# A change to a kernel

A Trainium2 kernel in Tile for eight cores. Each change is traced through the code before it is run; then its result is given, and at the end why.

## The inputs

From the reference program:

~~~python
D_MODEL = 1024
BATCH = 1
SEQ = 512
DEPTH = 1
GRID_W = 64
CTX_LEN = 256
D_INNER = 2 * D_MODEL
HEAD_DIM = 64
N_HEADS = D_INNER // HEAD_DIM
N_GROUPS = 8
HPG = N_HEADS // N_GROUPS
D_STATE = 128
SSM_CONV = 4
SSM_PAD = (2, 1)
CHUNK = 128
D_CONF = D_MODEL
CONF_KERNEL = 31
CONF_PAD = (CONF_KERNEL // 2, CONF_KERNEL // 2)
EPS = 1e-6
GN = N_GROUPS * D_STATE
X_END = D_INNER
B_END = X_END + GN
C_END = B_END + GN
DT_END = C_END + 2 * N_HEADS
Z_END = DT_END + D_INNER
GLU_END = Z_END + 2 * D_CONF
CG_END = GLU_END + D_CONF
IN_COLS = CG_END + 2 * D_MODEL
kernel_name = 'hybrid_ssd_conformer_prefix_block'
_first_inputs = setup_float32
_narrow_inputs = setup_float32
~~~

The reference program's inputs, by name, type and shape, before any split over the cores:

~~~text
x: bfloat16 [1, 512, 1024]
c: bfloat16 [1, 1024]
ctx: bfloat16 [1, 256, 1024]
c_ctx: bfloat16 [1024]
w_mod: bfloat16 [1, 1024, 3072]
b_mod: bfloat16 [1, 3072]
norm_w: bfloat16 [1, 1024]
w_in: bfloat16 [1, 1024, 11328]
ssm_conv_w: bfloat16 [1, 4, 4096]
ssm_conv_b: bfloat16 [1, 4096]
dt_bias: bfloat16 [1, 2, 32]
a_log: bfloat16 [1, 2, 32]
d_skip: bfloat16 [1, 32]
ssm_norm_w: bfloat16 [1, 2048]
w_out_ssm: bfloat16 [1, 2048, 1024]
conf_conv_w: bfloat16 [1, 31, 1024]
conf_conv_b: bfloat16 [1, 1024]
conf_ln_w: bfloat16 [1, 1024]
conf_ln_b: bfloat16 [1, 1024]
w_out_conf: bfloat16 [1, 1024, 1024]
w_out: bfloat16 [1, 1024, 1024]
final_norm_w: bfloat16 [1024]
~~~

## The kernel

This version passes the check below.

~~~python
from contextlib import ExitStack
import concourse.bass as bass
import concourse.tile as tile
from concourse import mybir
BF = mybir.dt.bfloat16
F32 = mybir.dt.float32
AF = mybir.ActivationFunctionType
ALU = mybir.AluOpType
SH = ("core_a", "core_b", "hbm")
GROUPS = [list(range(8))]
EPS = 1e-6
def input_shard_spec():
    return {
        "x": (None, SH, None),
        "ctx": (None, SH, None),
        "dt_bias": (None, None, SH),
        "a_log": (None, None, SH),
        "d_skip": (None, SH),
        "ssm_norm_w": (None, SH),
        "conf_conv_w": (None, None, SH),
        "conf_conv_b": (None, SH),
        "conf_ln_w": (None, SH),
        "conf_ln_b": (None, SH),
    }
def kernel(tc, ins, outs):
    nc = tc.nc
    V, S, G, T = nc.vector, nc.scalar, nc.gpsimd, nc.tensor
    out = outs[0]
    NS = mybir.DependencyInfo(mybir.DependencyClass.NoSync, mybir.DependencyReason.DATA)
    SY = mybir.DependencyInfo(mybir.DependencyClass.Sync, mybir.DependencyReason.DATA)
    with ExitStack() as st:
        sb = st.enter_context(tc.sbuf_pool(name="sb", bufs=1))
        wk = st.enter_context(tc.sbuf_pool(name="wk", bufs=2))
        dp = st.enter_context(tc.tile_pool(name="dp", bufs=1, space=bass.MemoryType.DRAM))
        psA = st.enter_context(tc.psum_pool(name="psA", bufs=8))
        st.enter_context(tc.manual_schedule())
        def bank(shape, dt=F32):
            return psA.tile(shape, dt, name="pa", tag="a")
        act_set = S.preload_act_table_set
        act = S.activation
        modall = sb.tile([128, 8, 4], F32, name="modall")
        gr = sb.tile([128, 8, 128], BF, name="gr")
        stall = sb.tile([128, 8, 24], F32, name="stall")
        tgA = [sb.tile([128, 8, 64], BF, name=f"tgA{b}") for b in range(2)]
        uA = sb.tile([128, 8, 64], BF, name="uA")
        ynA = [sb.tile([128, 8, 64], BF, name=f"ynA{h}") for h in range(2)]
        fall = [sb.tile([128, 8, 256], BF, name=f"fall{h}") for h in range(2)]
        xcA = sb.tile([128, 8, 256], BF, name="xcA")
        shared = [modall, gr, stall, *tgA, uA, *ynA, *fall, xcA]
        cc = st.enter_context(tc.collective(replica_groups=GROUPS, shared_outs=[t[:] for t in shared], sems=len(shared) + 2))
        xA = fall
        sems = list(cc.sems)
        ALL = dict(repeat="R p f -> S p R f")
        SCAT = dict(rearrange="R p S f -> S p R f")
        def send(dst, src, mode):
            sem = sems.pop(0)
            cc.remote_dma_broadcast_einops(dst[:], src, remote_sem=sem, **mode)
            cc.wait_inc(sem, 16, acquire=[dst[:]])
        PR = sb.tile([16, 128], BF, name="PR")
        PR2 = sb.tile([32, 128], BF, name="PR2")
        S.dma_start(out=PR[0:8, :], in_=ins["c"][0].rearrange("(k p) -> k p", p=128))
        S.dma_start(out=PR[8:16, :], in_=ins["c_ctx"][:].rearrange("(k p) -> k p", p=128))
        xb = sb.tile([96, 1024], BF, name="xb")
        nc.sync.dma_start(out=xb[0:64, :], in_=ins["x"][0])
        nc.sync.dma_start(out=xb[64:96, :], in_=ins["ctx"][0])
        act_set("natural_log_exp_and_others")
        psync = nc.sync.partition_id()
        wmv = ins["w_mod"][0].rearrange("(k p) c -> p k c", p=128)
        wmod = sb.tile([128, 8, 256], BF, name="wmod", tag="tM")
        wmg = sb.tile([128, 8, 128], BF, name="wmg")
        nc.sync.dma_start(out=wmod[:], in_=wmv[:, :, bass.ds(psync * 256, 256)])
        wv = ins["w_in"][0].rearrange("(k p) c -> p k c", p=128)
        wx = sb.tile([128, 8, 256], BF, name="wx", tag="tWX")
        wxv = wv[:, :, bass.ds(psync * 256, 256)]
        nc.sync.dma_start(out=wx[:], in_=wxv)
        ident = sb.tile([128, 128], BF, name="ident")
        G.memset(ident[:], 0.0)
        G.affine_select(out=ident[:], in_=ident[:], compare_op=ALU.not_equal, fill=1.0, base=0,
                        pattern=[[-1, 128]], channel_multiplier=1)
        G.dma_start(out=PR2[0:8, :], in_=ins["norm_w"][0].rearrange("(k p) -> k p", p=128))
        G.dma_start(out=PR2[8:32, :], in_=ins["b_mod"][0].rearrange("(k p) -> k p", p=128))
        ppool = nc.gpsimd.partition_id()
        P2 = sb.tile([64, 128], BF, name="P2")
        CWr = sb.tile([8, 512], BF, name="CWr")
        cw = ins["ssm_conv_w"][0]
        cb = ins["ssm_conv_b"]
        ones = sb.tile([128, 128], BF, name="ones")
        onesf = sb.tile([128, 128], F32, name="onesf")
        eps = sb.tile([128, 1], F32, name="eps")
        V.memset(eps[:], EPS)
        V.memset(ones[:], 1.0)
        V.memset(onesf[:], 1.0)
        inv256 = sb.tile([128, 128], BF, name="inv256")
        V.memset(inv256[:], 1.0 / 256)
        mhalf = sb.tile([128, 8], F32, name="mhalf")
        V.memset(mhalf[:], -0.5)
        RP = sb.tile([128, 2, 4, 776], BF, name="RP", tag="tRP")
        for lo, hi in ((0, 2), (514, 518), (774, 776)):
            V.memset(RP[:, :, :, lo:hi], 0.0)
        pvec = nc.vector.partition_id()
        PC = sb.tile([128, 36], F32, name="PC")
        wcol = sb.tile([128, 4, 8], BF, name="wcol")
        Up = sb.tile([128, 760], BF, name="Up", tag="tUP")
        V.memset(Up[:], 0.0)
        V.memset(wcol[96:128, :, 7:8], 0.0)
        def tri(name, dt, cm, step, op):
            m = sb.tile([128, 128], dt, name=name)
            G.affine_select(out=m[:], in_=(onesf if dt == F32 else ones)[:], compare_op=op, fill=0.0, base=0,
                            pattern=[[step, 128]], channel_multiplier=cm)
            return m
        wu = bank([128, 128])
        def warm(n):
            for _ in range(n):
                T.matmul(wu[:], lhsT=ones[:], rhs=ones[:], start=True, stop=True)
        warm(20)
        pr_ps = bank([128, 128], BF)
        T.transpose(pr_ps[:, 0:16], PR[0:16, :], ident[0:16, 0:16])
        warm(14)
        md_ps = bank([128, 2, 2])
        mod1 = sb.tile([128, 2, 2], F32, name="mod1")
        ms = sb.tile([96, 2], F32, name="ms")
        rstd = sb.tile([96, 1], F32, name="rstd")
        xn = sb.tile([96, 1024], BF, name="xn", tag="tXN")
        jk = sb.tile([96, 1024], BF, name="jk", tag="tJK")
        hT = sb.tile([128, 8, 768], BF, name="hT", tag="tH")
        cT = sb.tile([128, 16], F32, name="cT")
        ce = sb.tile([128, 16], F32, name="ce")
        sc = sb.tile([128, 2, 8], BF, name="sc")
        Ax = sb.tile([128, 2, 8], F32, name="Ax")
        Sx = sb.tile([128, 2, 8], F32, name="Sx")
        PRT = sb.tile([128, 32], F32, name="PRT")
        act(ce[:], pr_ps[:, 0:16], AF.Exp, scale=-1.0)
        act(jk[:, 0:512], xb[:, 0:512], AF.Square, scale=1.0 / 32, accum_out=ms[:, 0:1])
        V.scalar_tensor_tensor(out=jk[:, 512:1024], in0=xb[:, 512:1024], scalar=1.0 / 1024, in1=xb[:, 512:1024],
                               op0=ALU.mult, op1=ALU.mult, accum_out=ms[:, 1:2])
        V.tensor_copy(cT[:], pr_ps[:, 0:16])
        V.tensor_scalar(out=ce[:], in0=ce[:], scalar1=1.0, scalar2=None, op0=ALU.add)
        V.tensor_tensor(out=rstd[:], in0=ms[:, 0:1], in1=ms[:, 1:2], op=ALU.add)
        V.reciprocal(ce[:], ce[:])
        V.tensor_tensor(out=sc[:].rearrange("p a b -> p (a b)"), in0=ce[:], in1=cT[:], op=ALU.mult)
        act(rstd[:], rstd[:], AF.Ln, bias=eps[0:96])
        act(rstd[:], rstd[:], AF.Exp, scale=-0.5)
        V.tensor_scalar(out=xn[:], in0=xb[:], scalar1=rstd[:], scalar2=None, op0=ALU.mult)
        xps = [bank([128, 4, 96], BF) for _ in range(2)]
        for k in range(8):
            T.transpose(xps[k // 4][:, k % 4, :], xn[:, 128 * k:128 * k + 128], ident[0:96, 0:96])
        for b in range(2):
            for k in range(8):
                T.matmul(md_ps[:, b, :], lhsT=wmod[:, k, 128 * b:128 * b + 128], rhs=sc[:, :, k], start=(k == 0), stop=(k == 7))
        T.transpose(pr_ps[:, 16:48], PR2[:], ident[0:32, 0:32])
        xs = [sb.tile([128, 4, 64], BF, name=f"xs{i}") for i in range(2)]
        xc = sb.tile([128, 8, 32], BF, name="xc")
        V.tensor_copy(xs[0][:], xps[0][:, :, 0:64])
        S.copy(xs[1][:], xps[1][:, :, 0:64])
        i_mod1 = V.tensor_copy(mod1[:], md_ps[:])
        send(xA[0], xs[0][:].rearrange("p k t -> p (k t)"), ALL)
        send(modall, mod1[:].rearrange("p a b -> p (a b)"), ALL)
        send(xA[1], xs[1][:].rearrange("p k t -> p (k t)"), ALL)
        V.tensor_copy(xc[:, 0:4], xps[0][:, :, 64:96])
        S.copy(xc[:, 4:8], xps[1][:, :, 64:96])
        send(xcA, xc[:].rearrange("p k t -> p (k t)"), ALL)
        G.dma_start(out=P2[0:31, :], in_=ins["conf_conv_w"][0])
        G.dma_start(out=P2[31:32, :], in_=ins["conf_conv_b"][:, :])
        G.dma_start(out=P2[32:33, :], in_=ins["conf_ln_w"][:, :])
        G.dma_start(out=P2[33:34, :], in_=ins["conf_ln_b"][:, :])
        G.dma_start(out=P2[34:36, :], in_=ins["ssm_norm_w"][0].rearrange("(k p) -> k p", p=128))
        G.dma_start(out=CWr[0:4, 0:256], in_=cw[:, bass.ds(ppool * 256, 256)])
        G.dma_start(out=CWr[4:5, 0:256], in_=cb[:, bass.ds(ppool * 256, 256)])
        for j in range(2):
            G.dma_start(out=CWr[0:4, 256 + 128 * j:384 + 128 * j], in_=cw[:, bass.ds(ppool * 128 + 2048 + 1024 * j, 128)])
            G.dma_start(out=CWr[4:5, 256 + 128 * j:384 + 128 * j], in_=cb[:, bass.ds(ppool * 128 + 2048 + 1024 * j, 128)])
        V.tensor_copy(PRT[:], pr_ps[:, 16:48])
        V.tensor_scalar(out=PRT[:, 16:24], in0=PRT[:, 16:24], scalar1=1.0, scalar2=None, op0=ALU.add)
        mview = modall[:].rearrange("p r (b t) -> p t r b", t=2)
        def mod_coef(j):
            V.tensor_tensor(out=Ax[:, j, :], in0=mview[:, j, 4:8], in1=PRT[:, 16:24], op=ALU.add)
            V.tensor_tensor(out=Sx[:, j, :], in0=mview[:, j, 0:4], in1=PRT[:, 8:16], op=ALU.add)
            V.tensor_tensor(out=Ax[:, j, :], in0=Ax[:, j, :], in1=PRT[:, 0:8], op=ALU.mult)
        def modulate(j, k, eng):
            if j == 0:
                dst = hT[:, k, 0:512].rearrange("p (r t) -> p r t", t=64)
                src = xA[k // 4][:].rearrange("p r (k t) -> p k r t", t=64)[:, k % 4]
            else:
                dst = hT[:, k, 512:768].rearrange("p (r t) -> p r t", t=32)
                src = xcA[:].rearrange("p r (k t) -> p k r t", t=32)[:, k]
            if eng == 0:
                act(dst, src, AF.Identity, bias=Sx[:, j, k:k + 1], scale=Ax[:, j, k:k + 1])
            else:
                V.tensor_scalar(out=dst, in0=src, scalar1=Ax[:, j, k:k + 1], scalar2=Sx[:, j, k:k + 1],
                                op0=ALU.mult, op1=ALU.add)
        mod_coef(0)
        mod_coef(1)
        warm(30)
        px = [bank([128, 512]) for _ in range(2)]
        for k in range(8):
            modulate(0, k, k % 4 != 3)
            for b in range(2):
                T.matmul(px[b][:], lhsT=wx[:, k, 128 * b:128 * b + 128], rhs=hT[:, k, 0:512], start=(k == 0), stop=(k == 7))
        p2_ps = bank([128, 64], BF)
        T.transpose(p2_ps[:, 0:36], P2[0:36, :], ident[0:36, 0:36])
        S.copy(PC[:], p2_ps[:, 0:36])
        for k in range(8):
            modulate(1, k, k % 4 != 3)
        def wload(name, base, mul, n):
            w = sb.tile([128, 8, n], BF, name=name, tag="t" + name.upper())
            src = wv[:, :, bass.ds(psync * mul + base, n)] if mul else wv[:, :, base:base + n]
            return w, nc.sync.dma_start(out=w[:], in_=src)
        wq = [sb.tile([128, 2, 8, 128], BF, name=f"wq{i}", tag=f"tQ{i}") for i in range(2)]
        wgb, wga, wB, wC = (wq[i][:, j] for i in range(2) for j in range(2))
        def qload(w, base):
            gated.append(nc.sync.dma_start(out=w, in_=wv[:, :, bass.ds(psync * 128 + base, 128)]))
        gated = []
        wdt, g = wload("wdt", 4096, 0, 64)
        gated.append(g)
        qload(wgb, 7232)
        small = sb.tile([128, 20], BF, name="small")
        gated.append(nc.sync.dma_start(out=small[:, 0:8], in_=ins["dt_bias"][0].rearrange("a b -> (a b)").partition_broadcast(128)))
        gated.append(nc.sync.dma_start(out=small[:, 8:16], in_=ins["a_log"][0].rearrange("a b -> (a b)").partition_broadcast(128)))
        qload(wga, 6208)
        qload(wB, 2048)
        qload(wC, 3072)
        wcg, g = wload("wcg", 8256, 128, 128)
        gated.append(g)
        for g in gated:
            tc.add_manual_dep(g.ins, i_mod1.ins.name, SY, reason="weights behind the modulation exchange")
        nc.sync.dma_start(out=wmg[:], in_=wmv[:, :, bass.ds(psync * 128 + 2048, 128)])
        wz, _ = wload("wz", 4160, 256, 256)
        wgt, _ = wload("wgt", 9280, 256, 256)
        Qf = tri("Qf", BF, -1, 1, ALU.is_ge)
        Qb = tri("Qb", BF, 1, -1, ALU.is_ge)
        Pf = tri("Pf", BF, 1, -1, ALU.is_gt)
        Pb = tri("Pb", BF, -1, 1, ALU.is_gt)
        Qff = tri("Qff", F32, -1, 1, ALU.is_ge)
        Qbf = tri("Qbf", F32, 1, -1, ALU.is_ge)
        G.dma_start(out=small[:, 16:20], in_=ins["d_skip"][0].partition_broadcast(128))
        bmr = sb.tile([128, 128], BF, name="bmr")
        G.dma_start(out=bmr[:], in_=ins["b_mod"][0][bass.ds(ppool * 128 + 2048, 128)].partition_broadcast(128))
        I4 = sb.tile([128, 32], BF, name="I4")
        G.tensor_tensor(out=I4[:], in0=ident[:, 0:32], in1=ident[:, 32:64], op=ALU.add)
        for q in range(2, 4):
            G.tensor_tensor(out=I4[:], in0=I4[:], in1=ident[:, 32 * q:32 * q + 32], op=ALU.add)
        I2 = sb.tile([128, 64], BF, name="I2")
        G.tensor_tensor(out=I2[:], in0=ident[:, 0:64], in1=ident[:, 64:128], op=ALU.add)
        M4 = sb.tile([128, 128], F32, name="M4")
        G.tensor_copy(M4[:].rearrange("p (a b) -> p a b", b=32), I4[:].unsqueeze(1).broadcast_to([128, 4, 32]))
        scb = sb.tile([128, 8, 128], BF, name="scb")
        G.tensor_copy(scb[:], sc[:, 0, :].unsqueeze(2).broadcast_to([128, 8, 128]))
        for q in range(4):
            n = 8 if q < 3 else 7
            for j in range(4):
                G.tensor_copy(wcol[32 * q:32 * q + 32, j, 0:n], PC[32 * j:32 * j + 32, q:31:4])
        WD = sb.tile([128, 32, 32], BF, name="WD")
        G.tensor_tensor(out=WD[:], in0=wcol[:].rearrange("p j m -> p (j m)").unsqueeze(2).broadcast_to([128, 32, 32]),
                        in1=I4[:].unsqueeze(1).broadcast_to([128, 32, 32]), op=ALU.mult)
        def half(ap, h):
            return ap.rearrange("p (s h t) -> p h s t", h=2, t=32)[:, h]
        def dt_mm(c):
            for k in range(8):
                T.matmul(dt_ps[:, c, :], lhsT=hT[:, k, 128 * c:128 * c + 128], rhs=wdt[:, k, :], start=(k == 0), stop=(k == 7))
        def pack(b0, b1, lo, hi):
            for u in range(2):
                p0, q0 = 64 * u, 64 - 64 * u
                nc.sync.dma_start(out=RP[q0:q0 + 64, u, b0:b1, lo:hi - 1], in_=RP[p0:p0 + 64, u, b0:b1, lo + 1:hi])
        def fill(b, lo, p):
            n = p.shape[-1]
            S.copy(RP[0:64, 0, b, lo:lo + n], p[0:64, :])
            V.tensor_copy(RP[64:128, 1, b, lo:lo + n], p[64:128, :])
        def proj(w, col, tok0, n):
            p = bank([128, n])
            for k in range(8):
                T.matmul(p[:], lhsT=w[:, k, col:col + 128], rhs=hT[:, k, tok0:tok0 + n], start=(k == 0), stop=(k == 7))
            return p
        dts = sb.tile([128, 6, 8], F32, name="dts")
        da = sb.tile([128, 6, 8], F32, name="da")
        dtr = sb.tile([128, 6, 8], F32, name="dtr")
        sp = sb.tile([128, 6, 8], F32, name="sp")
        aneg = sb.tile([128, 8], F32, name="aneg")
        def dt_chain(lo, n):
            r = dtr[:, lo:lo + n, :]
            s_ = sp[:, lo:lo + n, :]
            V.tensor_tensor(out=r.rearrange("p c (d r) -> p c d r", d=2),
                            in0=dt_ps[:, lo:lo + n, :].rearrange("p c (d h) -> p c d h", d=2)[:, :, :, bass.ds(pvec * 4, 4)],
                            in1=small[:, 0:8].rearrange("p (d r) -> p d r", d=2).unsqueeze(1).broadcast_to([128, n, 2, 4]), op=ALU.add)
            act(s_, r, AF.Abs)
            act(s_, s_, AF.Exp, scale=-1.0)
            act(s_, s_, AF.Ln, bias=1.0)
        def dt_finish(lo, n):
            r = dtr[:, lo:lo + n, :]
            s_ = sp[:, lo:lo + n, :]
            V.scalar_tensor_tensor(out=dts[:, lo:lo + n, :], in0=r, scalar=0.0, in1=s_, op0=ALU.max, op1=ALU.add)
            V.scalar_tensor_tensor(out=da[:, lo:lo + n, :], in0=dts[:, lo:lo + n, :], scalar=-1.0,
                                   in1=aneg[:].unsqueeze(1).broadcast_to([128, n, 8]), op0=ALU.mult, op1=ALU.mult)
        blocks = ((wx, 0), (wx, 128), (wB, 0), (wC, 0))
        dgc = sb.tile([128, 2, 4, 2, 64], BF, name="dgc", tag="tDG")
        QD = sb.tile([128, 4, 2, 4, 128], BF, name="QD", tag="tGm")
        def qd(c, d):
            for r in range(4):
                if d == 0:
                    V.tensor_scalar(out=QD[:, c, 0, r, :], in0=Qf[:], scalar1=da[:, c, r:r + 1], scalar2=None, op0=ALU.mult)
                else:
                    G.tensor_scalar(out=QD[:, c, 1, r, :], in0=Qb[:], scalar1=da[:, c, 4 + r:5 + r], scalar2=1.0, op0=ALU.mult, op1=ALU.mult)
        dt_ps = bank([128, 6, 64])
        for c in range(6):
            dt_mm(c)
        act(aneg[:], small[:, 8:16], AF.Exp)
        for b in range(2):
            fill(b, 2, px[b])
        pack(0, 2, 0, 516)
        dt_chain(0, 6)
        dt_finish(0, 6)
        for c in range(4):
            qd(c, 1)
        qd(0, 0)
        pb = proj(wgb, 0, 0, 512)
        sg_ = sb.tile([128, 512], F32, name="sg_", tag="tSG")
        qd(1, 0)
        act(sg_[:], pb[:], AF.Abs)
        act(sg_[:], sg_[:], AF.Exp, scale=-1.0)
        act(sg_[:], sg_[:], AF.Ln, bias=1.0)
        V.scalar_tensor_tensor(out=sg_[:], in0=pb[:], scalar=0.0, in1=sg_[:], op0=ALU.min, op1=ALU.subtract)
        act(sg_[:], sg_[:], AF.Exp)
        qd(2, 0)
        pa = proj(wga, 0, 0, 512)
        V.tensor_tensor(out=Up[:, 0:752].rearrange("p (a b) -> p a b", b=94)[:, :, 15:79], in0=pa[:].rearrange("p (a b) -> p a b", b=64),
                        in1=sg_[:].rearrange("p (a b) -> p a b", b=64), op=ALU.mult)
        qd(3, 0)
        R = sb.tile([128, 4, 752], BF, name="R", tag="tR")
        Ud = dp.tile([128, 760], BF, name="Ud")
        nc.sync.dma_start(out=Ud[:], in_=Up[:])
        woc = sb.tile([128, 8, 1024], BF, name="woc")
        wocv = ins["w_out_conf"][0].rearrange("(k p) c -> p k c", p=128)
        nc.sync.dma_start(out=woc[:, 0:2], in_=wocv[:, 0:2])
        for q in range(4):
            nc.sync.dma_start(out=R[32 * q:32 * q + 32], in_=Ud[:, q:q + 752].rearrange("(j c) x -> c j x", j=4))
        CWT = sb.tile([128, 4, 5], F32, name="CWT")
        cw_ps = bank([128, 4, 16], BF)
        for b in range(4):
            T.transpose(cw_ps[:, b, 0:5], CWr[0:5, 128 * b:128 * b + 128], ident[0:5, 0:5])
        S.copy(CWT[:], cw_ps[:, :, 0:5])
        p = proj(wB, 0, 0, 512)
        fill(2, 2, p)
        p = proj(wC, 0, 0, 512)
        fill(3, 2, p)
        pack(2, 4, 0, 516)
        for k in (2, 4):
            nc.sync.dma_start(out=woc[:, k:k + 2], in_=wocv[:, k:k + 2])
        CWP = sb.tile([128, 2, 4, 2], F32, name="CWP")
        G.tensor_copy(CWP[0:64, 0], CWT[0:64, :, 0:4:2])
        G.tensor_copy(CWP[64:128, 0], CWT[0:64, :, 1:4:2])
        G.tensor_copy(CWP[0:64, 1], CWT[64:128, :, 1:4:2])
        G.tensor_copy(CWP[64:128, 1], CWT[64:128, :, 0:4:2])
        for b in (2, 3, 0, 1):
            for u in range(2):
                for j in range(2):
                    G.tensor_scalar(out=dgc[:, u, b, j, :], in0=I2[:], scalar1=CWP[:, u, b, j:j + 1], scalar2=1.0, op0=ALU.mult, op1=ALU.mult)
        G.tensor_scalar(out=bmr[:], in0=bmr[:], scalar1=0.5, scalar2=1.0, op0=ALU.mult, op1=ALU.mult)
        dskc = sb.tile([128, 2], F32, name="dskc")
        for h in range(2):
            G.tensor_copy(dskc[64 * h:64 * h + 64, :], small[64 * h:64 * h + 64, 16 + h:20:2])
        dgs = sb.tile([128, 2, 128], BF, name="dgs")
        for b in range(2):
            G.tensor_scalar(out=dgs[:, b, :], in0=ident[:], scalar1=dskc[:, b:b + 1], scalar2=1.0, op0=ALU.mult, op1=ALU.mult)
        E = sb.tile([128, 4, 512], BF, name="E", tag="tM")
        def seg(c):
            sg = bank([128, 512])
            T.matmul(sg[:], lhsT=Pf[:], rhs=QD[:, c, 0].rearrange("p r l -> p (r l)"), start=True, stop=False)
            T.matmul(sg[:], lhsT=Pb[:], rhs=QD[:, c, 1].rearrange("p r l -> p (r l)"), start=False, stop=True)
            act(E[:, c, :], sg[:], AF.Exp)
        seg(0)
        seg(1)
        for b, (w, col) in enumerate(blocks[:3]):
            p = proj(w, col, 512, 256)
            fill(b, 518, p)
            if b == 0:
                seg(2)
        pack(0, 3, 516, 776)
        wo = sb.tile([128, 8, 1024], BF, name="wo")
        wov = ins["w_out"][0].rearrange("(k p) c -> p k c", p=128)
        wosv = ins["w_out_ssm"][0].rearrange("(k p) c -> p k c", p=128)
        nc.sync.dma_start(out=woc[:, 6:8], in_=wocv[:, 6:8])
        cs = bank([128, 2, 6, 8])
        T.matmul(cs[:, 0], lhsT=onesf[:], rhs=da[:], start=True, stop=True)
        T.matmul(cs[:, 1, :, 0:4], lhsT=Qff[:], rhs=da[:, :, 0:4], start=True, stop=True)
        T.matmul(cs[:, 1, :, 4:8], lhsT=Qbf[:], rhs=da[:, :, 4:8], start=True, stop=True)
        dec = sb.tile([128, 2, 6, 8], F32, name="dec")
        act(dec[:].rearrange("p x a b -> p (x a b)"), cs[:].rearrange("p x a b -> p (x a b)"), AF.Exp)
        csb = sb.tile([128, 2, 6, 8], F32, name="csb")
        V.tensor_copy(csb[:], cs[:])
        we = sb.tile([128, 6, 8], F32, name="we")
        V.tensor_tensor(out=we[:], in0=csb[:, 0], in1=csb[:, 1], op=ALU.subtract)
        V.tensor_tensor(out=we[:, 4, 0:4], in0=we[:, 4, 0:4], in1=csb[:, 0, 5, 0:4], op=ALU.add)
        V.tensor_tensor(out=we[:, 5, 4:8], in0=we[:, 5, 4:8], in1=csb[:, 0, 4, 4:8], op=ALU.add)
        seg(3)
        act(we[:].rearrange("p a b -> p (a b)"), we[:].rearrange("p a b -> p (a b)"), AF.Exp)
        V.tensor_tensor(out=we[:], in0=we[:], in1=dts[:], op=ALU.mult)
        cf = bank([128, 8, 64])
        for m in range(8):
            for j in range(4):
                T.matmul(cf[32 * j:32 * j + 32], lhsT=WD[:, 8 * j + m, :],
                         rhs=R[:, j, :].rearrange("p (a b) -> p a b", b=94)[:, :, 4 * m:4 * m + 64],
                         start=(m == 0), stop=(m == 7), skip_group_check=True)
        uc = sb.tile([128, 512], BF, name="uc")
        act(uc[:], cf[:].rearrange("p a b -> p (a b)"), AF.Identity, bias=PC[:, 31:32])
        gp = bank([128, 128])
        for k in range(8):
            T.matmul(gp[:], lhsT=scb[:, k, :], rhs=wmg[:, k, :], start=(k == 0), stop=(k == 7))
        grow = sb.tile([128, 128], BF, name="grow")
        V.scalar_tensor_tensor(out=grow[:], in0=gp[:], scalar=0.5, in1=bmr[:], op0=ALU.mult, op1=ALU.add)
        send(gr, grow[:], ALL)
        act_set("silu_and_others")
        xsT = sb.tile([128, 4, 768], BF, name="xsT")
        def conv(b, col, tok0, n):
            cv = bank([128, n])
            for j in range(2):
                for u, r_ in enumerate((RP[:, 0], RP[:, 1])):
                    T.matmul(cv[64 * u:64 * u + 64, :], lhsT=dgc[:, u, b, j, :], rhs=r_[:, b, col + 2 * j:col + 2 * j + n],
                             start=(j == 0), stop=(j == 1), skip_group_check=True)
            return act(xsT[:, b, tok0:tok0 + n], cv[:], AF.Silu, bias=CWT[:, b, 4:5])
        conv(2, 0, 0, 512)
        ut = bank([128, 4, 128], BF)
        st6 = sb.tile([128, 4, 6], F32, name="st6")
        for i in range(4):
            T.transpose(ut[:, i, :], uc[:, 128 * i:128 * i + 128], ident[:])
        for i in range(4):
            i_st6 = V.bn_stats(st6[:, i, :], ut[:, i, :])
        send(stall, st6[:].rearrange("p a b -> p (a b)"), ALL)
        i_gate = conv(2, 516, 512, 256)
        flight = [i_gate] * 4
        def paced(g):
            tc.add_manual_dep(g.ins, flight.pop(0).ins.name, SY, reason="paced load")
            flight.append(g)
        for k in range(8):
            paced(nc.sync.dma_start(out=wo[:, k], in_=wov[:, k]))
        fnw = sb.tile([128, 256], BF, name="fnw")
        for q in range(4):
            nc.sync.dma_start(out=fnw[32 * q:32 * q + 32, :], in_=ins["final_norm_w"][256 * q:256 * q + 256].partition_broadcast(32))
        wos = []
        for name, n in (("tN", 6), ("tR", 3), ("tQ0", 1), ("tRP", 6)):
            t = sb.tile([128, n, 1024], BF, name="wos" + name, tag=name)
            wos += [t[:, i] for i in range(n)]
        conv(3, 0, 0, 512)
        for b in range(2):
            conv(b, 516, 512, 256)
        for b in range(2):
            conv(b, 0, 0, 512)
        for k in range(16):
            paced(nc.sync.dma_start(out=wos[k], in_=wosv[:, k]))
        xtk = sb.tile([128, 6, 256], BF, name="xtk")
        Btk = sb.tile([128, 6, 128], BF, name="Btk")
        SM = sb.tile([128, 2, 4, 128], BF, name="SM")
        sz = sb.tile([128, 2, 512], BF, name="sz")
        xw = sb.tile([128, 2, 6, 256], BF, name="xw")
        xd = sb.tile([128, 2, 4, 256], BF, name="xd", tag="tWX")
        hst = sb.tile([128, 2, 4, 256], BF, name="hst")
        Gm = sb.tile([128, 2, 4, 512], BF, name="Gm", tag="tGm")
        def mk_xw(d, c, n=1):
            V.tensor_tensor(out=xw[:, d, c:c + n].rearrange("p c (r q) -> p c r q", q=64),
                            in0=xtk[:, c:c + n].rearrange("p c (r q) -> p c r q", q=64),
                            in1=we[:, c:c + n, 4 * d:4 * d + 4].unsqueeze(3).broadcast_to([128, n, 4, 64]), op=ALU.mult)
        un = sb.tile([128, 4, 128], BF, name="un")
        ub = bank([128, 4, 128], BF)
        bt_ps = bank([128, 6, 128], BF)
        for c in range(6):
            T.transpose(bt_ps[:, c, :], xsT[:, 2, 128 * c:128 * c + 128], ident[:])
        S.copy(Btk[:], bt_ps[:])
        tpc = bank([128, 2, 256], BF)
        for c in range(2):
            for b in range(2):
                T.transpose(tpc[:, c, 128 * b:128 * b + 128], xsT[:, b, 512 + 128 * c:640 + 128 * c], ident[:])
        V.tensor_copy(xtk[:, 4:6, :], tpc[:])
        sT = bank([128, 4, 128])
        for c in range(4):
            T.matmul(sT[:, c, :], lhsT=xsT[:, 2, 128 * c:128 * c + 128], rhs=xsT[:, 3, 128 * c:128 * c + 128], start=True, stop=True)
        for d in range(2):
            mk_xw(d, 4, 2)
        sTc = sb.tile([128, 4, 128], BF, name="sTc")
        S.copy(sTc[:], sT[:])
        tpx = bank([128, 4, 256], BF)
        for c in range(4):
            for b in range(2):
                T.transpose(tpx[:, c, 128 * b:128 * b + 128], xsT[:, b, 128 * c:128 * c + 128], ident[:])
        S.copy(xtk[:, 0:4, :], tpx[:])
        for d in range(2):
            mk_xw(d, (0, 3)[d])
        for d in range(2):
            mk_xw(d, 1, 2)
        def mk_xd(d):
            G.tensor_tensor(out=xd[:, d].rearrange("p c (r q) -> p c r q", q=64),
                            in0=xtk[:, 0:4].rearrange("p c (r q) -> p c r q", q=64),
                            in1=dts[:, 0:4, 4 * d:4 * d + 4].unsqueeze(3).broadcast_to([128, 4, 4, 64]), op=ALU.mult)
        mk_xd(0)
        mvr = sb.tile([128, 4, 2], F32, name="mvr")
        st2 = sb.tile([128, 4, 48], F32, name="st2")
        V.tensor_copy(st2[:].rearrange("p i (r s) -> p i r s", s=6), stall[:].rearrange("p r (i s) -> p i r s", s=6))
        for i in range(4):
            V.bn_aggr(mvr[:, i, :], st2[:, i, :])
        lr = sb.tile([128, 4], F32, name="lr")
        V.tensor_scalar(out=lr[:], in0=mvr[:, :, 1], scalar1=EPS, scalar2=None, op0=ALU.add)
        G.tensor_tensor(out=lr[:], in0=lr[:], in1=mhalf[:, 0:4], op=ALU.pow)
        mk_xd(1)
        p = proj(wz, 0, 0, 512)
        act(sz[:, 0, :], p[:], AF.Silu)
        for d in range(2):
            hp = bank([128, 256])
            T.matmul(hp[:], lhsT=Btk[:, 4, :], rhs=xw[:, d, 4, :], start=True, stop=False)
            T.matmul(hp[:], lhsT=Btk[:, 5, :], rhs=xw[:, d, 5, :], start=False, stop=True)
            S.copy(hst[:, d, (0, 3)[d], :], hp[:])
        def step_mm(n):
            kps = bank([128, 2, 256])
            for d in range(2):
                c = (n, 3 - n)[d]
                T.matmul(kps[:, d, :], lhsT=Btk[:, c, :], rhs=xw[:, d, c, :], start=True, stop=True)
            return kps
        def step_dve(n, kps):
            hm = wk.tile([128, 2, 256], F32, name="hm")
            for d in range(2):
                c = (n, 3 - n)[d]
                V.tensor_tensor(out=hm[:, d].rearrange("p (r q) -> p r q", q=64), in0=hst[:, d, c].rearrange("p (r q) -> p r q", q=64),
                                in1=dec[:, 0, c, 4 * d:4 * d + 4].unsqueeze(2).broadcast_to([128, 4, 64]), op=ALU.mult)
            for d in range(2):
                c = (n, 3 - n)[d]
                nx = (c + 1, c - 1)[d]
                V.tensor_tensor(out=hst[:, d, nx, :], in0=hm[:, d], in1=kps[:, d, :], op=ALU.add)
        nb = sb.tile([128, 4], F32, name="nb")
        V.scalar_tensor_tensor(out=nb[:], in0=mvr[:, :, 0], scalar=-1.0, in1=lr[:], op0=ALU.mult, op1=ALU.mult)
        k0 = step_mm(0)
        p = proj(wz, 128, 0, 512)
        act(sz[:, 1, :], p[:], AF.Silu)
        k1 = step_mm(1)
        k2 = step_mm(2)
        scg = sb.tile([128, 512], BF, name="scg")
        p = proj(wcg, 0, 0, 512)
        act(scg[:], p[:], AF.Silu)
        for i in range(4):
            act(un[:, i, :], ut[:, i, :], AF.Identity, bias=nb[:, i:i + 1], scale=lr[:, i:i + 1])
        for d in range(2):
            V.tensor_tensor(out=SM[:, d], in0=sTc[:], in1=(Qf, Qb)[d][:].unsqueeze(1).broadcast_to([128, 4, 128]), op=ALU.mult)
        step_dve(0, k0)
        step_dve(1, k1)
        step_dve(2, k2)
        def mk_G(c):
            for d in range(2):
                (G if c == 3 else V).tensor_tensor(out=Gm[:, d, c].rearrange("p (r l) -> p r l", r=4), in0=E[:, c].rearrange("p (r l) -> p r l", r=4),
                                in1=SM[:, d, c, :].unsqueeze(1).broadcast_to([128, 4, 128]), op=ALU.mult)
        def scale_wo(eng, k):
            eng.tensor_tensor(out=wo[:, k, :], in0=wo[:, k, :], in1=gr[:].rearrange("p a b -> p (a b)"), op=ALU.mult)
        yo = sb.tile([128, 4, 512], BF, name="yo")
        def yoff(c):
            p = bank([128, 512])
            for d in range(2):
                T.matmul(p[:, 256 * d:256 * d + 256], lhsT=xsT[:, 3, 128 * c:128 * c + 128], rhs=hst[:, d, c, :], start=True, stop=True)
            V.tensor_tensor(out=yo[:, c].rearrange("p (a q) -> p a q", q=64), in0=p[:].rearrange("p (a q) -> p a q", q=64),
                            in1=dec[:, 1, c, :].unsqueeze(2).broadcast_to([128, 8, 64]), op=ALU.mult)
        mk_G(3)
        scale_wo(G, 4)
        for c in range(3):
            mk_G(c)
        tg = sb.tile([128, 2, 512], BF, name="tg")
        def gate(b):
            p = proj(wgt, 128 * b, 0, 512)
            act(tg[:, b, :], p[:], AF.Tanh, scale=0.5)
            send(tgA[b], tg[:, b, :].rearrange("p (s f) -> p s f", s=8), SCAT)
        gate(0)
        scale_wo(G, 5)
        for i in range(4):
            T.transpose(ub[:, i, :], un[:, i, :], ident[:])
        us = sb.tile([128, 512], BF, name="us")
        act(us[:], ub[:].rearrange("p a b -> p (a b)"), AF.Silu, bias=PC[:, 33:34], scale=PC[:, 32:33])
        uf = sb.tile([128, 512], BF, name="uf")
        V.tensor_tensor(out=uf[:], in0=us[:], in1=scg[:], op=ALU.mult)
        send(uA, uf[:].rearrange("p (s f) -> p s f", s=8), SCAT)
        for c in range(4):
            yoff(c)
        gate(1)
        for k in (6, 7):
            scale_wo(G, k)
        act_set("natural_log_exp_and_others")
        def ydiag(y, b):
            for c in range(4):
                for d in range(2):
                    for rr in range(2):
                        r = 2 * b + rr
                        T.matmul(y[64 * rr:64 * rr + 64, 128 * c:128 * c + 128], lhsT=xd[:, d, c, 64 * r:64 * r + 64],
                                 rhs=Gm[:, d, c, 128 * r:128 * r + 128], start=(c == 0 and d == 0), stop=False, skip_group_check=True)
        ys = [bank([128, 512]) for _ in range(2)]
        for b in range(2):
            ydiag(ys[b], b)
        yg = sb.tile([128, 2, 2, 256], BF, name="yg", tag="tXN")
        sq = sb.tile([128, 2, 2, 256], BF, name="sq", tag="tSG")
        gl = sb.tile([128, 2, 256], F32, name="gl", tag="tJK")
        grs = sb.tile([128, 2, 256], BF, name="grs")
        ygw = sb.tile([128, 2, 2, 256], BF, name="ygw", tag="tWCG")
        ynS = [sb.tile([128, 8, 2, 32], BF, name=f"ynS{h}") for h in range(2)]
        def yend(h):
            for b in range(2):
                for c in range(4):
                    for d in range(2):
                        T.matmul(half(ys[b][:, 128 * c:128 * c + 128], h), lhsT=yo[:, c, 256 * d + 128 * b:256 * d + 128 * b + 128],
                                 rhs=half(ident[:], h), start=False, stop=False, skip_group_check=True)
                T.matmul(half(ys[b][:], h), lhsT=dgs[:, b, :], rhs=half(xsT[:, b, 0:512], h), start=False, stop=True, skip_group_check=True)
                V.tensor_tensor(out=yg[:, b, h].rearrange("p (s t) -> p s t", t=32), in0=half(ys[b][:], h), in1=half(sz[:, b], h), op=ALU.mult)
                if b == 1:
                    V.tensor_tensor(out=sq[:, b, h], in0=yg[:, b, h], in1=yg[:, b, h], op=ALU.mult)
                else:
                    act(sq[:, b, h], yg[:, b, h], AF.Square)
            for b in range(2):
                V.tensor_scalar(out=ygw[:, b, h], in0=yg[:, b, h], scalar1=PC[:, 34 + b:35 + b], scalar2=None, op0=ALU.mult)
        def gnorm(h):
            gm = bank([128, 256])
            for b in range(2):
                T.matmul(gm[:], lhsT=inv256[:], rhs=sq[:, b, h], start=(b == 0), stop=(b == 1))
            act(gl[:, h], gm[:], AF.Ln, bias=eps[:])
            act(grs[:, h], gl[:, h], AF.Exp, scale=-0.5)
            V.tensor_tensor(out=ynS[h][:].rearrange("p s b t -> p b s t"), in0=ygw[:, :, h].rearrange("p b (s t) -> p b s t", t=32),
                            in1=grs[:, h].rearrange("p (s t) -> p s t", t=32).unsqueeze(1).broadcast_to([128, 2, 8, 32]), op=ALU.mult)
            send(ynA[h], ynS[h][:].rearrange("p s b t -> p s (b t)"), SCAT)
        def own_mm(p, lhs, rhs, first, last):
            for q in range(4):
                T.matmul(p[32 * q:32 * q + 32, :], lhsT=lhs, rhs=rhs[:, 256 * q:256 * q + 256],
                         start=first, stop=last, skip_group_check=True)
        br = sb.tile([128, 2, 2, 256], BF, name="br", tag="tUP")
        def conf_out(h):
            p = bank([128, 256])
            for r in range(8):
                own_mm(p, uA[:, r, 32 * h:32 * h + 32], woc[:, r, :], r == 0, r == 7)
            S.copy(br[:, 0, h], p[:])
        so = [None, None]
        def ssm_mm(h, lo, hi):
            if lo == 0:
                so[h] = bank([128, 256])
            for r in range(lo, hi):
                for b in range(2):
                    own_mm(so[h], ynA[h][:, r, 32 * b:32 * b + 32], wos[2 * r + b], r == 0 and b == 0, r == 7 and b == 1)
        def ssm_copy(h):
            S.copy(br[:, 1, h], so[h][:])
        m2 = sb.tile([128, 2, 2, 4, 32], BF, name="m2")
        mg = sb.tile([128, 2, 2, 4, 32], BF, name="mg")
        bt = {}
        def back_mm(a, h):
            bt[a, h] = [bank([128, 4, 32], BF) for _ in range(2)]
            for j in range(2):
                T.transpose(bt[a, h][j][:].rearrange("p a b -> p (a b)"), br[:, a, h, 128 * j:128 * j + 128], ident[:])
        def back_dve(a, h):
            for j in range(2):
                dst = (m2, mg)[a][:, h, j]
                g = tgA[j][:, 4 * (1 - a):4 * (1 - a) + 4, 32 * h:32 * h + 32]
                V.scalar_tensor_tensor(out=dst, in0=g, scalar=1.0, in1=bt[a, h][j][:], op0=ALU.add, op1=ALU.mult)
            if a and h == 0:
                V.tensor_tensor(out=mg[:, h], in0=mg[:, h], in1=m2[:, h], op=ALU.add)
        ops = [bank([128, 256]) for _ in range(2)]
        def wout_pre(h):
            for q in range(4):
                T.matmul(ops[h][32 * q:32 * q + 32, :], lhsT=ident[32 * h:32 * h + 32, 32 * h:32 * h + 32], rhs=xb[32 * h:32 * h + 32, 256 * q:256 * q + 256],
                         start=True, stop=False, skip_group_check=True)
        def wout(h, src=mg, js=(0, 1)):
            for j in js:
                for q in range(4):
                    own_mm(ops[h], src[:, h, j, q, :], wo[:, 2 * q + j, :], False, src is mg and j == 1 and q == 3)
        fo = sb.tile([128, 2, 256], BF, name="fo")
        fs = sb.tile([128, 2], F32, name="fs")
        fr = sb.tile([128, 2], F32, name="fr")
        def final_sum(h):
            jj = wk.tile([128, 256], BF, name="jj")
            act(jj[:], ops[h][:], AF.Square, scale=1.0 / 32, accum_out=fs[:, h:h + 1])
        def final(h):
            ft = bank([128, 1])
            T.matmul(ft[:], lhsT=M4[:], rhs=fs[:, h:h + 1], start=True, stop=True)
            act(fr[:, h:h + 1], ft[:], AF.Ln, bias=eps[:])
            act(fr[:, h:h + 1], fr[:, h:h + 1], AF.Exp, scale=-0.5)
            V.scalar_tensor_tensor(out=fo[:, h], in0=ops[h][:], scalar=fr[:, h:h + 1], in1=fnw[:], op0=ALU.mult, op1=ALU.mult)
            send(fall[h], fo[:, h], ALL)
        def store(h):
            dst = out[0].rearrange("(r h t) c -> h t r c", h=2, t=32)[h]
            for q in range(4):
                (nc.sync, (nc.sync, nc.scalar)[h])[q % 2].dma_start(out=dst[:, :, 256 * q:256 * q + 256], in_=fall[h][32 * q:32 * q + 32, :, :])
        yend(0)
        yend(1)
        gnorm(0)
        conf_out(0)
        gnorm(1)
        wout_pre(0)
        wout_pre(1)
        back_mm(0, 0)
        back_dve(0, 0)
        for k in range(4):
            scale_wo(V, k)
        conf_out(1)
        ssm_mm(0, 0, 8)
        ssm_copy(0)
        back_mm(0, 1)
        ssm_mm(1, 0, 2)
        back_mm(1, 0)
        back_dve(1, 0)
        back_dve(0, 1)
        ssm_mm(1, 2, 5)
        wout(0)
        final_sum(0)
        ssm_mm(1, 5, 8)
        ssm_copy(1)
        wout(1, m2, (0,))
        back_mm(1, 1)
        back_dve(1, 1)
        final(0)
        wout(1, m2, (1,))
        wout(1)
        final_sum(1)
        final(1)
        store(0)
        store(1)
~~~

## The check

Each version is built for the chip and then run in the instruction-level simulator with its race detector on. The run must end, and the outputs must be finite and agree with the reference within bounds. A version can fail by a data race, a semaphore race, a deadlock, NaN or inf, wrong values, a read of memory that it has not written, or a refusal by the build. The simulator fills memory that was never written with NaN and refuses most reads of bytes that still belong to an earlier tile. Tile gives a tile its slot at its first write; tiles of one tag take their slots in the order in which the code first writes them, while other ready work may be reordered; a deadlock over slots is found when the kernel is built.

## Change 1, to the kernel above

~~~diff
--- before.py
+++ after.py
@@ -47,8 +47,8 @@
         fall = [sb.tile([128, 8, 256], BF, name=f"fall{h}") for h in range(2)]
         xcA = sb.tile([128, 8, 256], BF, name="xcA")
         shared = [modall, gr, stall, *tgA, uA, *ynA, *fall, xcA]
-        cc = st.enter_context(tc.collective(replica_groups=GROUPS, shared_outs=[t[:] for t in shared], sems=len(shared) + 2))
-        xA = fall
+        cc = st.enter_context(tc.collective(replica_groups=GROUPS, shared_outs=[t[:] for t in shared], sems=len(shared) + 4))
+        xA = [t[:].rearrange("p r f -> p (r f)").rearrange("p (i r f) -> p i r f", i=2, r=8)[:, i] for t in fall for i in range(2)]
         sems = list(cc.sems)
         ALL = dict(repeat="R p f -> S p R f")
         SCAT = dict(rearrange="R p S f -> S p R f")
@@ -59,10 +59,10 @@
         PR = sb.tile([16, 128], BF, name="PR")
         PR2 = sb.tile([32, 128], BF, name="PR2")
         S.dma_start(out=PR[0:8, :], in_=ins["c"][0].rearrange("(k p) -> k p", p=128))
-        S.dma_start(out=PR[8:16, :], in_=ins["c_ctx"][:].rearrange("(k p) -> k p", p=128))
         xb = sb.tile([96, 1024], BF, name="xb")
         nc.sync.dma_start(out=xb[0:64, :], in_=ins["x"][0])
-        nc.sync.dma_start(out=xb[64:96, :], in_=ins["ctx"][0])
+        S.dma_start(out=xb[64:96, :], in_=ins["ctx"][0])
+        S.dma_start(out=PR[8:16, :], in_=ins["c_ctx"][:].rearrange("(k p) -> k p", p=128))
         act_set("natural_log_exp_and_others")
         psync = nc.sync.partition_id()
         wmv = ins["w_mod"][0].rearrange("(k p) c -> p k c", p=128)
@@ -73,6 +73,12 @@
         wx = sb.tile([128, 8, 256], BF, name="wx", tag="tWX")
         wxv = wv[:, :, bass.ds(psync * 256, 256)]
         nc.sync.dma_start(out=wx[:], in_=wxv)
+        P2 = sb.tile([64, 128], BF, name="P2")
+        nc.sync.dma_start(out=P2[0:31, :], in_=ins["conf_conv_w"][0])
+        nc.sync.dma_start(out=P2[31:32, :], in_=ins["conf_conv_b"][:, :])
+        nc.sync.dma_start(out=P2[32:33, :], in_=ins["conf_ln_w"][:, :])
+        nc.sync.dma_start(out=P2[33:34, :], in_=ins["conf_ln_b"][:, :])
+        nc.sync.dma_start(out=P2[34:36, :], in_=ins["ssm_norm_w"][0].rearrange("(k p) -> k p", p=128))
         ident = sb.tile([128, 128], BF, name="ident")
         G.memset(ident[:], 0.0)
         G.affine_select(out=ident[:], in_=ident[:], compare_op=ALU.not_equal, fill=1.0, base=0,
@@ -80,7 +86,6 @@
         G.dma_start(out=PR2[0:8, :], in_=ins["norm_w"][0].rearrange("(k p) -> k p", p=128))
         G.dma_start(out=PR2[8:32, :], in_=ins["b_mod"][0].rearrange("(k p) -> k p", p=128))
         ppool = nc.gpsimd.partition_id()
-        P2 = sb.tile([64, 128], BF, name="P2")
         CWr = sb.tile([8, 512], BF, name="CWr")
         cw = ins["ssm_conv_w"][0]
         cb = ins["ssm_conv_b"]
@@ -129,17 +134,17 @@
         Ax = sb.tile([128, 2, 8], F32, name="Ax")
         Sx = sb.tile([128, 2, 8], F32, name="Sx")
         PRT = sb.tile([128, 32], F32, name="PRT")
+        act(jk[:, 0:512], xb[:, 0:512], AF.Square, scale=1.0 / 32, accum_out=ms[:, 0:1])
         act(ce[:], pr_ps[:, 0:16], AF.Exp, scale=-1.0)
-        act(jk[:, 0:512], xb[:, 0:512], AF.Square, scale=1.0 / 32, accum_out=ms[:, 0:1])
         V.scalar_tensor_tensor(out=jk[:, 512:1024], in0=xb[:, 512:1024], scalar=1.0 / 1024, in1=xb[:, 512:1024],
                                op0=ALU.mult, op1=ALU.mult, accum_out=ms[:, 1:2])
+        V.tensor_tensor(out=rstd[:], in0=ms[:, 0:1], in1=ms[:, 1:2], op=ALU.add)
         V.tensor_copy(cT[:], pr_ps[:, 0:16])
         V.tensor_scalar(out=ce[:], in0=ce[:], scalar1=1.0, scalar2=None, op0=ALU.add)
-        V.tensor_tensor(out=rstd[:], in0=ms[:, 0:1], in1=ms[:, 1:2], op=ALU.add)
+        act(rstd[:], rstd[:], AF.Ln, bias=eps[0:96])
+        act(rstd[:], rstd[:], AF.Exp, scale=-0.5)
         V.reciprocal(ce[:], ce[:])
         V.tensor_tensor(out=sc[:].rearrange("p a b -> p (a b)"), in0=ce[:], in1=cT[:], op=ALU.mult)
-        act(rstd[:], rstd[:], AF.Ln, bias=eps[0:96])
-        act(rstd[:], rstd[:], AF.Exp, scale=-0.5)
         V.tensor_scalar(out=xn[:], in0=xb[:], scalar1=rstd[:], scalar2=None, op0=ALU.mult)
         xps = [bank([128, 4, 96], BF) for _ in range(2)]
         for k in range(8):
@@ -153,17 +158,13 @@
         V.tensor_copy(xs[0][:], xps[0][:, :, 0:64])
         S.copy(xs[1][:], xps[1][:, :, 0:64])
         i_mod1 = V.tensor_copy(mod1[:], md_ps[:])
-        send(xA[0], xs[0][:].rearrange("p k t -> p (k t)"), ALL)
-        send(modall, mod1[:].rearrange("p a b -> p (a b)"), ALL)
-        send(xA[1], xs[1][:].rearrange("p k t -> p (k t)"), ALL)
+        for i in range(4):
+            send(xA[i], xs[i // 2][:, 2 * (i % 2):2 * (i % 2) + 2].rearrange("p k t -> p (k t)"), ALL)
+            if i == 0:
+                send(modall, mod1[:].rearrange("p a b -> p (a b)"), ALL)
         V.tensor_copy(xc[:, 0:4], xps[0][:, :, 64:96])
         S.copy(xc[:, 4:8], xps[1][:, :, 64:96])
         send(xcA, xc[:].rearrange("p k t -> p (k t)"), ALL)
-        G.dma_start(out=P2[0:31, :], in_=ins["conf_conv_w"][0])
-        G.dma_start(out=P2[31:32, :], in_=ins["conf_conv_b"][:, :])
-        G.dma_start(out=P2[32:33, :], in_=ins["conf_ln_w"][:, :])
-        G.dma_start(out=P2[33:34, :], in_=ins["conf_ln_b"][:, :])
-        G.dma_start(out=P2[34:36, :], in_=ins["ssm_norm_w"][0].rearrange("(k p) -> k p", p=128))
         G.dma_start(out=CWr[0:4, 0:256], in_=cw[:, bass.ds(ppool * 256, 256)])
         G.dma_start(out=CWr[4:5, 0:256], in_=cb[:, bass.ds(ppool * 256, 256)])
         for j in range(2):
@@ -179,7 +180,7 @@
         def modulate(j, k, eng):
             if j == 0:
                 dst = hT[:, k, 0:512].rearrange("p (r t) -> p r t", t=64)
-                src = xA[k // 4][:].rearrange("p r (k t) -> p k r t", t=64)[:, k % 4]
+                src = xA[k // 2].rearrange("p r (k t) -> p k r t", t=64)[:, k % 2]
             else:
                 dst = hT[:, k, 512:768].rearrange("p (r t) -> p r t", t=32)
                 src = xcA[:].rearrange("p r (k t) -> p k r t", t=32)[:, k]
@@ -189,18 +190,15 @@
                 V.tensor_scalar(out=dst, in0=src, scalar1=Ax[:, j, k:k + 1], scalar2=Sx[:, j, k:k + 1],
                                 op0=ALU.mult, op1=ALU.add)
         mod_coef(0)
-        mod_coef(1)
-        warm(30)
+        warm(40)
         px = [bank([128, 512]) for _ in range(2)]
         for k in range(8):
             modulate(0, k, k % 4 != 3)
             for b in range(2):
                 T.matmul(px[b][:], lhsT=wx[:, k, 128 * b:128 * b + 128], rhs=hT[:, k, 0:512], start=(k == 0), stop=(k == 7))
-        p2_ps = bank([128, 64], BF)
-        T.transpose(p2_ps[:, 0:36], P2[0:36, :], ident[0:36, 0:36])
-        S.copy(PC[:], p2_ps[:, 0:36])
+        mod_coef(1)
         for k in range(8):
-            modulate(1, k, k % 4 != 3)
+            modulate(1, k, 1)
         def wload(name, base, mul, n):
             w = sb.tile([128, 8, n], BF, name=name, tag="t" + name.upper())
             src = wv[:, :, bass.ds(psync * mul + base, n)] if mul else wv[:, :, base:base + n]
@@ -303,6 +301,9 @@
         for c in range(6):
             dt_mm(c)
         act(aneg[:], small[:, 8:16], AF.Exp)
+        p2_ps = bank([128, 64], BF)
+        T.transpose(p2_ps[:, 0:36], P2[0:36, :], ident[0:36, 0:36])
+        S.copy(PC[:], p2_ps[:, 0:36])
         for b in range(2):
             fill(b, 2, px[b])
         pack(0, 2, 0, 516)
~~~

### Trace

1. The hunks in order.
 - Hunk 1: `sems` goes from `len(shared) + 2` to `+ 4`, and `xA` becomes four views over `fall[0]` and `fall[1]`.
 - Hunk 2: the `ctx` load of `xb[64:96]` and the `c_ctx` load of `PR[8:16]` are both on the scalar queue, in that order.
 - Hunks 3 and 4: `P2` is declared earlier, and its five loads move to `nc.sync`.
 - Hunk 5: the statistics on S and V (`jk`, `ms`, `rstd`, `ce`, `cT`, `sc`) are reordered.
 - Hunk 6: four `xA` sends replace two, with `modall` after the first, and the old P2 loads on G are removed.
 - Hunk 7: `modulate` reads `xA[k // 2]` with `k % 2`.
 - Hunk 8: `mod_coef(1)` moves after the first modulate loop, `warm(30)` becomes `warm(40)`, `modulate(1, k, 1)` is used for every k, and the `p2_ps`/`PC` block is removed here.
 - Hunk 9: the `p2_ps`/`PC` block reappears after `act(aneg[:], ...)`.

2. Do the semaphores suffice? `shared` holds modall, gr, stall (3), tgA (2), uA (1), ynA (2), fall (2) and xcA (1), which makes 11. The pool therefore has 15 entries. The sends are xA 4, modall 1, xcA 1, gr 1, stall 1, tgA 2, uA 1, ynA 2 and fall 2, a total of 15. Each `sems.pop(0)` takes its own semaphore with one wait of 16, so the list runs out exactly and no two sends share a count.

3. Do the views cover the right bytes? `fall[h]` is [128, 8, 256], so `(r f)` has 2048 elements. The split `i=2, r=8` leaves f = 128, and each view is [128, 8, 128] over a contiguous 1024 elements.
 - Send i=0: `xs[0][:, 0:2]` gives [128, 128], going to `xA[0]`, the first half of fall[0].
 - Send i=1: `xs[0][:, 2:4]` goes to the second half of fall[0].
 - Send i=3: `xs[1][:, 2:4]` goes to the second half of fall[1].

 On the read side, k=0 takes `xA[0]` index 0. k=3 takes `xA[1]` index 1, which is chunk 3, held in `xs[0][:, 3]`. k=7 takes `xA[3]` index 1, which is `xs[1][:, 3]`. The regrouping `p r (k t) -> p k r t` with t=64 gives k=2, so the source is [128, 8, 64], matching `dst`. Indices agree.

4. Can a later remote write into `fall` overtake a reader of `xA`? `send(fall[h], fo[:, h], ALL)` on any core follows `ssm_mm`, which needs `ynA` from all eight cores. Each core's `ynA` derives from `hT`, built by its own `modulate(0, k, ...)`. All reads of the views therefore precede any peer's final write.

5. Are the reordered statistics still fed? `rstd` is summed from `ms[:, 0:1]` (S, Square) and `ms[:, 1:2]` (V), both written earlier in the text. Ln and Exp follow, and then `xn`. `ce` is Exp, plus one, reciprocal, and then times `cT`. Every read still follows its writer. `eps` is filled by `V.memset` beforehand. The two loads in hunk 2 write disjoint partitions of `xb` and `PR`, and consumers follow them in the text.

6. Does moving `mod_coef(1)` starve anything? `modulate(0, ...)` uses only `Ax[:, 0]` and `Sx[:, 0]`. `mod_coef(1)` fills index 1 before the second loop. With `eng` = 1 the chunk goes to `V.tensor_scalar` with [128, 1] F32 pointer scalars, both from SBUF tiles, and the bf16 source and destination lie in SBUF. This is legal.

7. What about the PSUM slots, with `bufs=8` and tag `a`? First writes go to wu (0), pr_ps (1), md_ps (2), xps (3, 4) and px (5, 6). Formerly p2_ps took 7; now dt_ps takes 7 and p2_ps needs a slot that an earlier tile gives up. The last use of `wu` is `warm(40)`, earlier on the TensorE queue. No cycle appears: pb then wants another such slot, and pr_ps's last read, `V.tensor_copy(PRT[:], ...)`, is already past.

8. `P2` itself: rows 0–30, 31, 32, 33 and 34–35 are loaded, so `P2[0:36, :]` is full when the transpose reads it. The writers are now on `nc.sync` ahead of the reader in the text.

9. Who writes `PC` before its first read? The only writer is `S.copy(PC[:], p2_ps[:, 0:36])`. Previously it stood just before `modulate(1, ...)`. Now it stands after `act(aneg[:], small[:, 8:16], AF.Exp)`, which follows `dt_ps = bank([128, 6, 64])` and the `dt_mm` loop.

 The readers of `PC` in text order begin with this one, just after `scb`:

 `G.tensor_copy(wcol[32 * q:32 * q + 32, j, 0:n], PC[32 * j:32 * j + 32, q:31:4])`

 This loop is plain Python at kernel level, not inside a function. It lies after `M4` and `scb`, and before `def half`, `dts`, `blocks`, `dgc`, `QD` and `dt_ps`. It is therefore emitted before the moved `S.copy`. Is there perhaps another writer, such as a memset of `PC`? The setup memsets cover `ident`, `eps`, `ones`, `onesf`, `inv256`, `mhalf`, `RP`, `Up` and `wcol[96:128, :, 7:8]`; none names `PC`.

10. Following the trips. At q=0, j=0, n=8, the read is `PC[0:32, 0:31:4]`, columns 0, 4, ..., 28. At q=1, j=2 it is `PC[64:96, 1:31:4]`. At q=3, j=3, n=7 it is columns 3, 7, ..., 27 of partitions 96–127. All 16 reads touch bytes that nothing has written at that point in the program.

 Could the dependency tracker turn this into a wait on the later `S.copy`? The tracker works from access history in emission order. A read emitted ahead of the write can only make the write follow it (write after read), never the reverse. A tile gets its slot at its first write, so on these reads `PC` does not even own one yet. A conventional outcome is a refused or NaN-bearing read of unwritten memory.

11. If the read were let through, `wcol` would carry NaN into `WD`, then the `cf` matmuls, `uc` and the outputs. The other readers (`PC[:, 31:32]` in `act(uc...)`, `PC[:, 32:34]` in `us`, `PC[:, 34 + b...]` in `yend`) come after the moved copy and are served.

12. Weighing. The sends, views, semaphores, PSUM slots and statistics close. The one fault is the sixteen `wcol` copies reading `PC` ahead of its only writer, and it holds on every schedule, since program order fixes it. The forecast is that the version fails on a read of memory never written, met before any NaN could reach an output. A build-time refusal of the same read is the lesser possibility.

Verdict before the run: it reads memory that it has not written, or goes out of bounds (chance of passing: 3 in 100).

### Result

The version read memory that it had not written, or went out of bounds.

~~~text
concourse.bass_interp.WorkerFailure: Worker process crashed during simulation: 1 (exit code 1), 3 (exit code 1), 4 (exit code 1), 6 (exit code 1)
Worker 1 raised RuntimeError: Attempt to read data for sbuf tensor PC_168 (id: 32) accessed memory that's uninitialized
(The other workers' errors are in this exception's `raised`, and on stderr.)
~~~

## Trying a fix

Steps 9 and 10 found it. The message's `PC_168` is `PC`, read uninitialized on worker 1 by the `wcol` copies ahead of its only writer. The repair moves those copies and their reader `WD` behind the late `S.copy(PC[:], ...)`, so the change's placement of `PC` stays.

~~~diff
--- before.py
+++ after.py
@@ -244,11 +244,4 @@
         scb = sb.tile([128, 8, 128], BF, name="scb")
         G.tensor_copy(scb[:], sc[:, 0, :].unsqueeze(2).broadcast_to([128, 8, 128]))
-        for q in range(4):
-            n = 8 if q < 3 else 7
-            for j in range(4):
-                G.tensor_copy(wcol[32 * q:32 * q + 32, j, 0:n], PC[32 * j:32 * j + 32, q:31:4])
-        WD = sb.tile([128, 32, 32], BF, name="WD")
-        G.tensor_tensor(out=WD[:], in0=wcol[:].rearrange("p j m -> p (j m)").unsqueeze(2).broadcast_to([128, 32, 32]),
-                        in1=I4[:].unsqueeze(1).broadcast_to([128, 32, 32]), op=ALU.mult)
         def half(ap, h):
             return ap.rearrange("p (s h t) -> p h s t", h=2, t=32)[:, h]
@@ -305,4 +298,11 @@
         T.transpose(p2_ps[:, 0:36], P2[0:36, :], ident[0:36, 0:36])
         S.copy(PC[:], p2_ps[:, 0:36])
+        for q in range(4):
+            n = 8 if q < 3 else 7
+            for j in range(4):
+                G.tensor_copy(wcol[32 * q:32 * q + 32, j, 0:n], PC[32 * j:32 * j + 32, q:31:4])
+        WD = sb.tile([128, 32, 32], BF, name="WD")
+        G.tensor_tensor(out=WD[:], in0=wcol[:].rearrange("p j m -> p (j m)").unsqueeze(2).broadcast_to([128, 32, 32]),
+                        in1=I4[:].unsqueeze(1).broadcast_to([128, 32, 32]), op=ALU.mult)
         for b in range(2):
             fill(b, 2, px[b])
~~~

All sixteen copies now follow the write of `PC`, and `WD` still precedes the `cf` matmuls. No tile or space is added. The GpSimd queue now holds these copies until `PC` is written, which needs nothing that GpSimd issues later, so no cycle appears. The remaining risk is a fault that the crash hid, most likely in the four views over `fall` and their sends. Chance of passing: 88 in 100.

The patched version passed the check.

The patched version passed in the simulator, not on a chip. It cures the fault: all sixteen copies now read a filled `PC`. The run also bears out the views over `fall` and the fifteen semaphores. Given up is the early place of the `wcol` and `WD` work in the text; on GpSimd it stands just before the `qd` calls, as before. Putting the transpose and copy back ahead of the loop would also do, at the cost of their late place.

## Why change 1 failed

Dependencies follow the order in which the code writes the accesses. A read written ahead of the only write can hold that write back, but it cannot wait for it. Before the change, the transpose and copy stood ahead of the `wcol` loop, and that order alone protected the taps.

A chip would be harmed (not run): `wcol` would take leftover SBUF bytes into `WD`, the `cf` matmuls and the output.

The trace in hindsight. Steps 9 and 10 decided it, and they hold.

Step 7 is false in "md_ps (2), xps (3, 4)": the `xps` transposes are written ahead of the `md_ps` matmuls, so the two xps take 2 and 3 and md_ps takes 4. The rest of the step does not turn on it: dt_ps still takes 7, and no cycle appears.

Step 10's "does not even own one yet" rests on the slot rule and is not needed. The failing run settled step 12's doubt: the simulator stopped it, not the build. The patched version passed, so the crash hid no second fault that the check can find.

To carry over. When a block that holds a tile's only writer is moved later, list every reader of that tile between the old and new places, including loops on another engine that build constants such as `wcol`.
